# A change to a kernel

A Trainium2 kernel in Tile. Each change is traced through the code before it is run; then its result is given, and at the end why.

## The inputs

From the reference program:

~~~python
D_MODEL = 1024
BATCH = 1
SEQ = 256
DEPTH = 2
HEAD_DIM = 64
NSA_HEADS = 8
NSA_GROUPS = 2
CMP_BLOCK = 32
CMP_STRIDE = 16
CMP_HIDDEN = 256
SEL_BLOCK = 64
SEL_TOPK = 8
NSA_WINDOW = 512
SWA_HEADS = 8
SWA_GROUPS = 2
SWA_WINDOW = 128
FOX_HEADS = 8
FOX_GATE_BIAS = 3.0
Q_BLOCK = 128
REL_BUCKETS = 32
REL_MAX_DIST = 128
D_FF = 2816
N_BRANCH = 3
LN_EPS = 1e-5
DN_ALPHA = (2 * DEPTH) ** 0.25
DN_BETA = (8 * DEPTH) ** -0.25
W_A = NSA_HEADS * HEAD_DIM
KV_A = NSA_GROUPS * HEAD_DIM
W_B = SWA_HEADS * HEAD_DIM
KV_B = SWA_GROUPS * HEAD_DIM
W_C = FOX_HEADS * HEAD_DIM
D_IN = W_A + 6 * KV_A + 3 * NSA_HEADS + W_B + 2 * KV_B + 3 * W_C + FOX_HEADS
N_MIXERS = 2
SSD_D_INNER = 2 * D_MODEL
SSD_HEAD_DIM = 64
SSD_N_HEADS = SSD_D_INNER // SSD_HEAD_DIM
SSD_N_GROUPS = 4
SSD_HEADS_PER_GROUP = SSD_N_HEADS // SSD_N_GROUPS
SSD_D_STATE = 128
SSD_D_CONV = 4
SSD_CHUNK = 128
SSD_CONV_DIM = SSD_D_INNER + 2 * SSD_N_GROUPS * SSD_D_STATE
ATT_HEAD_DIM = 64
ROPE_THETA = 500000.0
def setup_inputs(seed=0):
    out = dict(first_inputs(seed))
    for name, value in second_inputs(seed + 1).items():
        if name != "x":
            out[name + "_2"] = value
    return out
def setup_inputs(seed=0):
    import zlib
    import numpy as np
    out = dict(_drawn_inputs(seed))
    spreads = {}
    factors = {'cmp_pe_k': 28.302,
     'cmp_pe_v': 5.167,
     'swa_sinks': 7.675,
     'fox_b_f': 39.64,
     'b_gate': 51.826,
     'ssd_conv_b_2': 3.151,
     'ssd_d_2': 30.103,
     'ssd_norm_w_2': 5.033,
     'moe_b_router_group_2': 18.366,
     'moe_b_router_expert_2': 6.492}
    for name, (base, spread) in spreads.items():
        noise = np.random.default_rng([zlib.crc32(name.encode()), seed]).standard_normal(out[name].shape)
        drawn = base * np.exp(spread * noise) if base else spread * noise
        out[name] = jnp.asarray(drawn.astype(out[name].dtype))
    for name, factor in factors.items():
        out[name] = (out[name] * factor).astype(out[name].dtype)
    return out
~~~

## The kernel

This version passes the check below. Parts that the changes do not touch are left out, as marked.

~~~python
import math
from contextlib import ExitStack, contextmanager
import numpy as np
import concourse.bass as bass
import concourse.tile as tile
from concourse import mybir
from concourse._compat import with_exitstack
F32 = mybir.dt.float32
F32R = mybir.dt.float32r
I32 = mybir.dt.int32
AF = mybir.ActivationFunctionType
ALU = mybir.AluOpType
AX = mybir.AxisListType
PSUM = bass.MemoryType.PSUM
D = 1024
# ... lines 16 to 22 stand in the diff
TAIL = 4
MTAIL = 4
SC2 = 2
DTAIL = 2
W2 = 4
F = 2816
DEPTH = 2
ALPHA = float((2 * DEPTH) ** 0.25)
LN_EPS = 1e-5
RMS_EPS = 1e-5
NEG = -1e30
TWO_PI = (6.28125, 0.0019350051879882812, 3.0199159819e-07)
PI_DOWN = 3.1415925
@with_exitstack
def tile_stack(ctx: ExitStack, tc: tile.TileContext, a: dict, out: bass.AP):
    nc = tc.nc
    def pool(name, bufs, space=bass.MemoryType.SB, side=None):
# ... lines 40 to 44 left out
    def raw_tile(shape, name="w"):
        return wraw.tile(shape, F32, tag="w", name=name)
    behind = {}
    order = mybir.DependencyInfo(mybir.DependencyClass.NoSync, mybir.DependencyReason.DATA)
    def split_tile(shape):
        t = whl.tile([128, 2] + list(shape[1:]), F32R, tag="w8", name="whl")
        return t[:, 0], t[:, 1]
    def follow(x, *before):
        for y in before:
            if y is not None:
# ... lines 55 to 65 left out
    def split(w, shape):
        hi, lo = split_tile(shape)
        after_norm(nc.scalar.activation(out=hi, in_=w, func=AF.Copy),
                   nc.vector.tensor_tensor(out=lo, in0=w, in1=hi.bitcast(F32), op=ALU.subtract))
        return hi, lo
    def xh(c, t=None):
        return X["h"][:, :, c, :] if t is None else X["h"][:, t, c, :]
    def xl(c, t=None):
        return X["l"][:, :, c, :] if t is None else X["l"][:, t, c, :]
    def acc_half(accs, t, wh, wl, mh, ml, first, last):
        for hf in range(2):
            hs = slice(hf * 512, (hf + 1) * 512)
            mm3(accs[t][hf], mh[:, t * 128:(t + 1) * 128], ml[:, t * 128:(t + 1) * 128], wh[:, hs], wl[:, hs], first=first, last=last, skip=True)
    def acc_second(accs, c, n, wh, wl, mh, ml):
        for t in range(2):
            acc_half(accs, t, wh, wl, mh, ml, first=(c == 0), last=(c == n - 1))
    def acc_tiles(p, name, tags=None):
        return [[p.tile([128, 512], F32, tag=(tags or name) + str(2 * t + hf), name=f"{name}{2 * t + hf}") for hf in range(2)] for t in range(2)]
    def tail_half(accs, ks):
        def f(t):
            ts = slice(t * 128, (t + 1) * 128)
            for hf in range(2):
                hs = slice(hf * 512, (hf + 1) * 512)
                for n, (wh, wl, mh, ml) in enumerate(ks):
                    mm3(accs[t][hf], mh[:, ts], ml[:, ts], wh[:, hs], wl[:, hs], first=False, last=(n == len(ks) - 1), skip=True)
        return f
    def project_group(tiles, ws):
        for c in range(KC):
            for i, (wh, wl, n) in enumerate(ws):
                mm3(tiles[i // 2][0:n, i % 2, :], wh[:, c], wl[:, c], xh(c), xl(c),
                    first=(c == 0 and i % 2 == 0), last=(c == KC - 1), skip=True)
        return [tiles[i // 2][:, i % 2, :] for i in range(len(ws))]
    def load_cols(src, c0, n=256):
        t = raw_tile([128, KC, n])
        behind["load"] = nc.sync.dma_start(out=t, in_=src[:, c0:c0 + n].rearrange("(c p) m -> p c m", p=128))
        return t
    def load_rows(src, r0, n=2):
        t = raw_tile([128, n, D])
        nc.sync.dma_start(out=t, in_=src[r0 * 128:(r0 + n) * 128, :].rearrange("(c p) m -> p c m", p=128))
        return t
    def mm3(o, wh, wl, xh, xl, first, last, skip=False):
        nc.tensor.matmul(out=o, lhsT=wh, rhs=xh, start=first, stop=False, skip_group_check=skip)
        nc.tensor.matmul(out=o, lhsT=wh, rhs=xl, start=False, stop=False, skip_group_check=skip)
        return nc.tensor.matmul(out=o, lhsT=wl, rhs=xh, start=False, stop=last, skip_group_check=skip)
# ... lines 110 to 112 left out
    nc.vector.memset(ones, 1.0 / D)
# ... lines 114 to 121 left out
    def load_params(pp, pq):
        rows = []
        for name, pat in prow:
            ap = a[name].rearrange(pat, p=128)
            rows.append((name, ap, ap.shape[0]))
        base = 0
        stage = []
        for i in range(2):
            t = pp.tile([128, 128], F32, tag="prow", name=f"prow{i}")
            nc.vector.memset(t, 0.0)
            stage.append(t)
# ... lines 133 to 151 left out
    X = {}
    def x_tile(key, shape=(128, 2, KC, 128), dtype=F32R):
        return xp.tile(list(shape), dtype, tag="x" + key, name="x" + key)
    X["k"] = xp.tile([128, 2, D], F32, tag="xk", name="xk")
    def new_x():
        X["h"], X["l"] = x_tile("h"), x_tile("l")
    def turn_x(trp, t, hf, src, tag):
        ps = trp.tile([128, 4, 128], F32, tag=tag, name="xps")
        for c in range(4):
            nc.tensor.transpose(ps[:, c, :], src[:, c * 128:(c + 1) * 128], ident)
        cs = slice(hf * 4, hf * 4 + 4)
        return (nc.scalar.activation(out=X["h"][:, t, cs, :], in_=ps, func=AF.Copy),
                nc.vector.tensor_tensor(out=X["l"][:, t, cs, :], in0=ps, in1=X["h"][:, t, cs, :].bitcast(F32), op=ALU.subtract))
    last_tanh = []
    def tanh(out, in_, **kw):
        last_tanh[:-3] = []
        last_tanh.append(nc.scalar.activation(out=out, in_=in_, func=AF.Tanh, **kw))
# ... lines 169 to 172 left out
    def warm(out, n, after):
        for _ in range(n):
            x = nc.tensor.matmul(out=out, lhsT=ones, rhs=ones.unsqueeze(1).to_broadcast([128, 2, 128]), start=True, stop=True,
                                 skip_group_check=True)
            tc.add_manual_dep(x.ins, after.ins.name, order, reason="clock")
    def spread(ap):
        return ap.unsqueeze(0).to_broadcast([128, ap.shape[0]])
    def by_rows(ap):
        return ap.rearrange("p (k f) -> p f k", k=4)
    def finish(accs, last, scale, g, b, trp, tag="tr", room=None, dealt=False, was_dealt=False, write=None, loaded=False, before=(None, None)):
        behind["act0"], behind["dve0"] = before
        with pool(name="lnt", bufs=2) as tmp, ExitStack() as own:
            if room is not None:
                room = own.enter_context(pool(name="lnr", bufs=1, side=room))
                gb = room.tile([128, 2, D], F32, name="gb")
                r = room.tile([128, 2, D], F32, name="lnx")
            else:
                gb = raw_tile([128, 2, D], "gb")
                r = X["k"]
            for i, p in enumerate((g, b)):
# ... lines 193 to 197 left out
            if write is None:
# ... lines 199 to 207 left out
            def summed(t, hf):
                hs = slice(hf * 512, (hf + 1) * 512)
                k, z = X["k"][:, t, hs], r[:, t, hs]
                if was_dealt:
                    dve(V.scalar_tensor_tensor(out=flat(z), in0=by_rows(k), scalar=ALPHA * scale, in1=flat(accs[t][hf]), op0=ALU.mult, op1=ALU.add))
                else:
                    dve(V.scalar_tensor_tensor(out=z, in0=k, scalar=ALPHA * scale, in1=accs[t][hf], op0=ALU.mult, op1=ALU.add))
                dve(V.bn_stats(out=sm[t][0][:, hf * 6:hf * 6 + 6], in_=z))
            def centred(t):
# ... lines 217 to 223 left out
                for hf in range(2):
                    hs = slice(hf * 512, (hf + 1) * 512)
                    dve(V.scalar_tensor_tensor(out=r[:, t, hs], in0=r[:, t, hs], scalar=mv[:, 0:1], in1=gb[:, 0, hs], op0=ALU.subtract, op1=ALU.mult))
# ... lines 227 to 229 left out
            def scaled(t, hf):
                hs = slice(hf * 512, (hf + 1) * 512)
                y, bias, rs = r[:, t, hs], gb[:, 1, hs], sm[t][2]
                k = y if write is not None else X["k"][:, t, hs]
# ... lines 234 to 237 left out
                if write is not None:
# ... lines 239 to 246 left out
            if write is None:
# ... lines 248 to 252 left out
            if write is None:
# ... lines 254 to 262 left out
    def ffn(w1, w2, g, b, setup=None):
        NG = F // 256
        with pool(name="accps", bufs=1, space=PSUM) as aps, pool(name="gups", bufs=1, space=PSUM) as gps, \
                pool(name="trps", bufs=2, space=PSUM) as trp, pool(name="ffnt", bufs=2) as tmp:
            if setup is not None:
                setup = setup(trp)
            raw, hs, marked = {}, {}, []
            def load(G):
                for q in range(2):
                    t = raw_tile([128, 4, 2, 256])
                    for i in range(2):
                        c0 = i * F + G * 256
                        nc.sync.dma_start(out=t[:, :, i, :], in_=w1[q * 512:(q + 1) * 512, c0:c0 + 256].rearrange("(c p) m -> p c m", p=128))
                    raw[G, q] = t
                raw[G, 2] = load_rows(w2, 2 * G)
            def gate_up(G):
# ... lines 279 to 282 left out
                ws = []
                for k in range(0, KC, 2):
                    w = raw[G, k // 4][:, k % 4:k % 4 + 2].rearrange("p c i m -> p c (i m)")
                    hi, lo = split(w, [128, 2, 512])
                    ws += [(hi[:, i, :], lo[:, i, :]) for i in range(2)]
                turns = [(k, t) for t in range(2) for k in range(KC)] if G == 0 else [(k, t) for k in range(KC) for t in range(2)]
                for k, t in turns:
                    mm3(gu[:, t, :], xh(k, t), xl(k, t), *ws[k], first=(k == 0), last=(k == KC - 1), skip=True)
# ... lines 291 to 297 left out
            def turned(G, e):
                ps = trp.tile([128, 2, S], F32, tag="tr", name="hT")
# ... lines 300 to 303 left out
                hl = tmp.tile([128, 2, S], F32R, tag="hlo", name="hlo", bufs=3)
# ... lines 305 to 308 left out
            def down(G):
                hh, hl = hs.pop(G)
                return [split(raw[G, 2][:, j, :], [128, D]) + (hh[:, j, :], hl[:, j, :]) for j in range(2)]
            load(0)
            for G in range(NG):
# ... lines 314 to 324 left out
                if G == 1:
                    two = [aps.tile([128, 2, 512], F32, tag=f"acc{t}", name=f"acc{t}") for t in range(2)]
                    accs = [[a_[:, hf, :] for hf in range(2)] for a_ in two]
# ... lines 328 to 369 left out
    def setup_mix(pp, pq):
# ... lines 371 to 397 left out
        ps = pq.tile([16, TW], F32, tag="tr", name="ptr")
# ... lines 399 to 405 left out
        ts = [bias_tile(pp, h, nc.gpsimd, 8) for h in range(8)]
# ... lines 407 to 411 left out
    def token_mix(l):
        w_in, w_gate, w_out = a["w_in"][l], a["w_gate"][l], a["w_out"][l]
        with ExitStack() as st:
# ... lines 415 to 420 left out
            pop = st2.enter_context(pool(name="pop", bufs=2, space=PSUM))
            def load(src, c0, n=256):
                t = raw_tile([128, KC, n])
                nc.sync.dma_start(out=t, in_=src[:, c0:c0 + n].rearrange("(c p) m -> p c m", p=128))
                return t
# ... lines 426 to 468 left out
            def branch_gate(r):
                gt = ap_.tile([128, 2, D], F32, tag="gt", name="gt", bufs=1)
                for hf in range(2):
# ... lines 472 to 474 left out
                    ws = []
# ... lines 476 to 489 left out
            def branch_out(r, w, pair, oh, ol, gt, done=None):
                for q in range(2):
                    t = raw_tile([128, 4, 512])
                    cs = slice(q * 512, q * 512 + 512)
# ... lines 494 to 498 left out
                    ws = []
# ... lines 500 to 503 left out
                    for i in range(2):
                        ts = slice(i * 128, (i + 1) * 128)
# ... lines 506 to 515 left out
            gt = branch_gate(0)
            t = load(w_in, 512)
            ws = []
# ... lines 519 to 523 left out
            for n, ps in enumerate(project_group([pps.tile([128, 2, S], F32, tag="pp", name="pp") for _ in range(2)], ws)):
# ... lines 525 to 531 left out
            def compress_load(i, nm):
                w1 = a[f"cmp_{nm}_w1"][l].rearrange("(h i d) m -> h d i m", h=2, d=64)
                ts = []
# ... lines 535 to 542 left out
            def compress(i, ts):
                hp4 = scp.tile([128, 256], F32, tag="sc", name="hid4")
                for k in range(16):
                    o = k % 4 * 32
                    nc.tensor.matmul(out=hp4[o:o + 32], lhsT=blk[:, i, k, :], rhs=ts[k // 8][:, k % 8, :], start=(k < 4), stop=(k >= 12),
                                     skip_group_check=True, tile_position=(0, o))
# ... lines 549 to 562 left out
                hT = wk.tile([128, 2, 2, 4, 32], F32, tag="hidT", name="hidT", bufs=1)
# ... lines 564 to 568 left out
            ts, w2 = compress_load(0, "k")
            hT = compress(0, ts)
# ... lines 571 to 589 left out
            ts, w2 = compress_load(1, "v")
            hT = compress(1, ts)
# ... lines 592 to 623 left out
                s = wk.tile([128, 2, 4, 32], F32, tag="cs", name="cs", bufs=1)
# ... lines 625 to 719 left out
            gt = branch_gate(1)
# ... lines 721 to 753 left out
            gt = branch_gate(2)
# ... lines 755 to 757 left out
            accs = acc_tiles(acp, "macc")
            mh = [ap_.tile([128, 4, S], F32R, tag=k, name="mh", bufs=n) for k, n in (("q", 2), ("ka", 1))]
            ml = [ap_.tile([128, 4, S], F32R, tag=k, name="ml", bufs=n) for k, n in (("q", 2), ("kb", 1))]
            def done(q, t):
# ... lines 762 to 764 left out
                ts = slice(t * 128, (t + 1) * 128)
# ... lines 766 to 777 left out
    DI, HS, GS = 2048, 32, 4
# ... lines 779 to 795 left out
        ps = pp.tile([128, S], F32, tag="pp", name="pp")
# ... lines 797 to 808 left out
    def ssd(g, b):
        w_in, w_out = a["ssd_w_in_2"][0], a["ssd_w_out_2"][0]
        with ExitStack() as st:
# ... lines 812 to 832 left out
            ts = [load_cols(w_in, DI + 2048 + i * 256) for i in range(2)]
            early = [acp.tile([128, 2, S], F32, tag=f"sacc{i}", name="early") for i in range(2)]
            for c, ps in enumerate(project_group(early, [cols(t, k * 128) for t in ts for k in range(2)])):
                conv(ps, 16 + c, bc[:, 0, c, :])
            t = raw_tile([128, KC, 32])
# ... lines 838 to 850 left out
            nc.vector.tensor_tensor(out=da, in0=dt, in1=arow.unsqueeze(1).to_broadcast([128, 2, HS]), op=ALU.mult)
# ... lines 852 to 855 left out
            nc.tensor.matmul(out=ps, lhsT=da[:, 0, :], rhs=tri, start=True, stop=False, skip_group_check=True)
            nc.tensor.matmul(out=ps[:, 128:256], lhsT=da[:, 1, :], rhs=tri[:, 0:128], start=False, stop=True, skip_group_check=True)
# ... lines 858 to 860 left out
            cs = big.tile([128, 2, HS], F32, name="cs")
# ... lines 862 to 865 left out
            nc.vector.tensor_copy(out=cs, in_=ps)
# ... lines 867 to 881 left out
            def mix(j, xs, csb, y):
                e = wk.tile([128, 2, 384], F32, tag="e", name="e")
                for k in range(2):
                    h = 2 * j + k
                    nc.scalar.activation(out=e[:, k, 0:256], in_=csb[:, h % 4, :], func=AF.Relu, bias=cs[:, 0, h:h + 1], scale=-1.0)
                    nc.scalar.activation(out=e[:, k, 256:384], in_=csb[:, h % 4, 128:256], func=AF.Relu, bias=cs[:, 1, h:h + 1], scale=-1.0)
                nc.scalar.activation(out=e, in_=e, func=AF.Exp, scale=-1.0)
                nc.vector.tensor_tensor(out=e, in0=e, in1=cbm[:, j // 4, :].unsqueeze(1).to_broadcast([128, 2, 384]), op=ALU.mult)
# ... lines 890 to 893 left out
                nc.vector.tensor_tensor(out=xr, in0=pt.rearrange("p i (h d) -> p i h d", h=2),
                                        in1=dth[:, :, 2 * j:2 * j + 2].unsqueeze(3).to_broadcast([128, 2, 2, 64]), op=ALU.mult)
                yp = yps.tile([128, S], F32, tag="y", name="yp")
                for part in range(2):
                    for k in range(2):
                        o = yp[k * 64:k * 64 + 64]
                        if part == 0:
                            nc.tensor.matmul(out=o, lhsT=xr[:, 0, k, :], rhs=e[:, k, 0:256], start=True, stop=False, skip_group_check=True)
                        else:
                            nc.tensor.matmul(out=o[:, 128:256], lhsT=xr[:, 1, k, :], rhs=e[:, k, 256:384], start=False, stop=True,
                                             skip_group_check=True)
                nc.vector.scalar_tensor_tensor(out=y, in0=xs, scalar=dcol[:, j:j + 1], in1=yp, op0=ALU.mult, op1=ALU.add)
            accs = acc_tiles(acp, "sacc")
            parts = {}
            rows = {}
            def normed(k, y):
# ... lines 910 to 914 left out
                ms = late.tile([128, S], F32, tag="ms", name="ms", bufs=1)
                nc.vector.tensor_scalar(out=ms, in0=ps, scalar1=2.0, scalar2=None, op0=ALU.mult)
                rs = rsqrt_tile(late, ms, eps_r)
                for j in range(4):
                    nc.vector.scalar_tensor_tensor(out=y[:, j, :], in0=y[:, j, :], scalar=col("ssd_norm_w_2", 4 * k + j), in1=rs,
                                                   op0=ALU.mult, op1=ALU.mult)
                    yh = late.tile([128, S], F32R, tag="yh", name="yh", bufs=5 + TAIL)
                    yl = late.tile([128, S], F32R, tag="yl", name="yl", bufs=5 + TAIL)
                    nc.scalar.activation(out=yh, in_=y[:, j, :], func=AF.Copy)
                    nc.vector.tensor_tensor(out=yl, in0=y[:, j, :], in1=yh.bitcast(F32), op=ALU.subtract)
                    parts[4 * k + j] = (yh, yl)
            def out_w(j):
                if j % 2 == 0:
                    rows[0] = load_rows(w_out, j)
                return split(rows[0][:, j % 2, :], [128, D]) + parts.pop(j)
            for k in range(GS):
                y = late.tile([128, 4, S], F32, tag="yg", name="yg")
                for i in range(2):
                    csb = wk.tile([128, 4, S], F32, tag="csb", name="csb")
                    p = 2 * k + i
                    nc.scalar.dma_start(out=csb, in_=csd[4 * p:4 * p + 4, :].unsqueeze(0).to_broadcast([128, 4, S]))
                    tx = load_cols(w_in, DI + p * 256)
                    if p == 4:
                        behind["early"] = behind["load"]
                    tz = load_cols(w_in, p * 256)
                    for c in range(2):
# ... lines 941 to 950 left out
                        if 0 < k < 3:
                            acc_second(accs, j - 4, 16, *out_w(j - 4))
# ... lines 953 to 955 left out
            for j in range(8, 16 - TAIL):
                acc_second(accs, j, 16, *out_w(j))
# ... lines 958 to 961 left out
            finish(accs, tail_half(accs, tail), 1.0, g, b, trp, room="left", dealt=True, loaded=True)
    def dilated(g_, b_):
        wq, wo = a["attn_w_qkv_2"][0], a["attn_w_o_2"][0]
        with ExitStack() as st:
# ... lines 966 to 974 left out
            pop = st2.enter_context(pool(name="pop", bufs=1, space=PSUM))
# ... lines 976 to 982 left out
            nc.scalar.dma_start(out=pi, in_=a["positions_2"].to_broadcast([128, S]))
# ... lines 984 to 988 left out
            nc.vector.tensor_scalar(out=kk, in0=kk, scalar1=12582912.0, scalar2=None, op0=ALU.subtract)
# ... lines 990 to 1004 left out
            def load128(c0):
                t = raw_tile([128, KC, 128])
                behind["load"] = nc.sync.dma_start(out=t, in_=wq[:, c0:c0 + 128].rearrange("(c p) m -> p c m", p=128))
                return t
            def rope(ps, scale, dst=None, kz=None):
                f = wk.tile([128, S], F32, tag="rf", name="rf")
                nc.scalar.activation(out=f, in_=ps, func=AF.Copy, scale=scale)
# ... lines 1012 to 1016 left out
                if dst is not None:
                    nc.vector.tensor_tensor(out=dst, in0=f, in1=t, op=ALU.add)
                else:
                    for k in range(2):
                        pr = slice(k * 64, k * 64 + 64)
                        nc.vector.tensor_tensor(out=kz[pr, k, :], in0=f[pr], in1=t[pr], op=ALU.add)
            kzs = []
            for i in range(6):
# ... lines 1025 to 1027 left out
                kzs.append(kz)
            def heads(j):
                qs, ks, vs = [], [], []
                for p in range(3):
                    c0 = p * 1536 + j * 128
                    if j == 2 and p == 0:
                        behind["early"] = behind["load"]
# ... lines 1035 to 1040 left out
                    nc.scalar.activation(out=f, in_=ps, func=AF.Copy)
# ... lines 1042 to 1046 left out
                    qs.append(q)
                    ks.append(kz)
                    vs.append(v)
                return qs, ks, vs
            def attention(j, qs, ks, vs, scp, ptp, pop):
                pts = []
                for k in range(2):
                    m = wk.tile([128, 16], F32, tag="m", name="m")
                    ss = []
                    for p in range(3):
# ... lines 1057 to 1060 left out
                        for i, (sl, bs) in enumerate(((slice(0, 128), masks[:, p, 128:256]), (slice(128, 384), masks[:, p, :]))):
# ... lines 1062 to 1064 left out
                        ss.append(s)
                    for p in range(3):
                        for i, sl in enumerate((slice(0, 128), slice(128, 384))):
# ... lines 1068 to 1073 left out
                    for p in range(3):
                        for i, sl in enumerate((slice(0, 128), slice(128, 384))):
# ... lines 1076 to 1080 left out
                        nc.scalar.activation(out=pT, in_=pt, func=AF.Copy)
                        js.append(pT)
                    pts.append(js)
                po = pop.tile([128, S], F32, tag="po", name="po")
                for p in range(3):
                    for part in range(2):
                        for k in range(2):
                            o = po[k * 64:k * 64 + 64]
                            v = vs[p][:, part, k * 64:k * 64 + 64]
                            if part == 0:
                                nc.tensor.matmul(out=o, lhsT=v, rhs=pts[k][p][:, 0:256], start=(p == 0), stop=False, skip_group_check=True)
                            else:
                                nc.tensor.matmul(out=o[:, 128:256], lhsT=v, rhs=pts[k][p][:, 256:384], start=False, stop=(p == 2),
                                                 skip_group_check=True)
                nc.scalar.activation(out=oh[:, j, :], in_=po, func=AF.Copy)
                nc.vector.tensor_tensor(out=ol[:, j, :], in0=po, in1=oh[:, j, :].bitcast(F32), op=ALU.subtract)
            for j in range(3):
                attention(j, *heads(j), scp, ptp, pop)
# ... lines 1099 to 1101 left out
            acp = st.enter_context(pool(name="dacc", bufs=1, space=PSUM))
            accs = acc_tiles(acp, "dacc")
            with pool(name="scp2", bufs=SC2, space=PSUM) as scp, pool(name="ptp2", bufs=3 - SC2, space=PSUM) as ptp, \
                    pool(name="pop2", bufs=1, space=PSUM) as pop:
                rows = {}
                def out_w(j):
                    if j % 2 == 0:
                        rows[0] = load_rows(wo, j)
                    return split(rows[0][:, j % 2, :], [128, D]) + (oh[:, j, :], ol[:, j, :])
                attention(3, *parts, scp, ptp, pop)
                for j in range(4 - DTAIL):
                    acc_second(accs, j, 4, *out_w(j))
                ops = [out_w(j) for j in range(4 - DTAIL, 4)]
            st3.close()
# ... lines 1116 to 1122 stand in the diff
    rb = const.tile([128, DEPTH, 36], F32, name="rb")
    def setup_moe():
        nc.gpsimd.dma_start(out=iota, in_=a["c_iota"])
        for l in range(DEPTH):
            for h in range(2):
                nc.gpsimd.dma_start(out=rw[:, l, h * 4:h * 4 + 4, 0:4], in_=a["moe_w_router_group_2"][l][h * 512:(h + 1) * 512, :].rearrange("(p k) m -> p k m", k=4))
                nc.gpsimd.dma_start(out=rw[:, l, h * 4:h * 4 + 4, 4:36], in_=a["moe_w_router_expert_2"][l][h * 512:(h + 1) * 512, :].rearrange("(p k) m -> p k m", k=4))
            nc.gpsimd.dma_start(out=rb[:, l, 0:4], in_=spread(a["moe_b_router_group_2"][l]))
            nc.gpsimd.dma_start(out=rb[:, l, 4:36], in_=spread(a["moe_b_router_expert_2"][l]))
        yield
    def router_parts(rp, l):
        rs = rp.tile([128, KC, 72], F32R, name="rs")
        follow(nc.scalar.activation(out=rs[:, :, 0:36], in_=rw[:, l], func=AF.Copy), behind["act"])
        follow(nc.vector.tensor_tensor(out=rs[:, :, 36:72], in0=rw[:, l], in1=rs[:, :, 0:36].bitcast(F32), op=ALU.subtract), behind["dve"])
        return rs
    def moe(l, g_, b_, rs, write=False):
        w_g, w_u, w_d = a["moe_w_gate_2"][l], a["moe_w_up_2"][l], a["moe_w_down_2"][l]
        with ExitStack() as st:
            acp = st.enter_context(pool(name="eacc", bufs=1, space=PSUM))
            accs = acc_tiles(acp, "eacc")
# ... lines 1143 to 1145 left out
            mp = st3.enter_context(pool(name="em", bufs=2, space=PSUM))
            st4 = st.enter_context(ExitStack())
            ahead = [st4.enter_context(pool(name=f"ahead{i}", bufs=1)) for i in range(AHEAD)]
            gup = st4.enter_context(pool(name="egu", bufs=1, space=PSUM))
            def T(shape, name, dtype=F32):
                return rt.tile(shape, dtype, name=name)
            turn = [-1]
            slots = [(s[0], int(s[1:] or 0)) for s in ORDER[l].split()]
            pt = mp.tile([128, 2, 72], F32, tag="m", name="lgp")
            for t in range(2):
                for c in range(KC):
                    nc.tensor.matmul(out=pt[:, t, :], lhsT=xh(c, t), rhs=rs[:, c, :], start=(c == 0 and t == 0), stop=False, skip_group_check=True)
                    nc.tensor.matmul(out=pt[:, t, 0:36], lhsT=xl(c, t), rhs=rs[:, c, 0:36], start=False, stop=(c == KC - 1 and t == 1), skip_group_check=True)
# ... lines 1159 to 1161 left out
            nc.vector.tensor_tensor(out=lo, in0=pt[:, :, 36:72], in1=rb[:, l, :].unsqueeze(1).to_broadcast([128, 2, 36]), op=ALU.add)
# ... lines 1163 to 1169 left out
                nc.vector.tensor_copy(out=f, in_=ix)
                return v, f
            gv, gi = top(lg[:, :, 0:8], "g")
            far = T([128, 2, 4], "far")
            for i in range(2):
                nc.vector.tensor_scalar(out=far[:, i, :], in0=iota[:, 0:4], scalar1=gi[:, i, 0:1], scalar2=-3.0e38,
                                        op0=ALU.not_equal, op1=ALU.mult)
            lm = T([128, 2, NE], "lm")
            nc.vector.tensor_tensor(out=lm.rearrange("p i (g j) -> p i g j", g=4), in0=lg[:, :, 8:40].rearrange("p i (g j) -> p i g j", g=4),
                                    in1=far.unsqueeze(3).to_broadcast([128, 2, 4, 8]), op=ALU.add)
            ev, ei = top(lm, "e")
            mk = T([128, 2, NE], "mk")
            for i in range(2):
# ... lines 1183 to 1189 stand in the diff
            nc.tensor.matmul(out=ps[:, 1, :], lhsT=tri[:, 0:128], rhs=mk[:, 1, :], start=True, stop=False)
            nc.tensor.matmul(out=ps[:, 1, :], lhsT=allones, rhs=mk[:, 0, :], start=False, stop=True)
            nc.tensor.matmul(out=ps[:, 2, :], lhsT=allones, rhs=mk[:, 0, :], start=True, stop=False)
            x = nc.tensor.matmul(out=ps[:, 2, :], lhsT=allones, rhs=mk[:, 1, :], start=False, stop=True)
            warm(gup.tile([128, HID], F32, tag="u", name="idle")[:, 0:256], W2, x)
            rk = T([128, 2, NE], "rk")
            nc.vector.tensor_tensor(out=rk, in0=ps[:, 0:2, :], in1=mk, op=ALU.mult)
            nc.vector.tensor_scalar(out=rk, in0=rk, scalar1=-1.0, scalar2=None, op0=ALU.add)
            gt = T([128, 2, NE], "gt")
            def weights():
                ge = T([128, 2, 4], "ge")
                nc.vector.tensor_tensor(out=ge, in0=lg[:, :, 0:4], in1=gv[:, :, 0:1].to_broadcast([128, 2, 4]), op=ALU.subtract)
                nc.scalar.activation(out=ge, in_=ge, func=AF.Exp)
                gw = T([128, 2], "gw")
                nc.vector.reduce_sum(out=gw, in_=ge, axis=AX.X)
                nc.vector.reciprocal(out=gw, in_=gw)
                w2 = T([128, 2, 2], "w2")
                nc.vector.tensor_tensor(out=w2, in0=ev[:, :, 0:2], in1=ev[:, :, 0:1].to_broadcast([128, 2, 2]), op=ALU.subtract)
                nc.scalar.activation(out=w2, in_=w2, func=AF.Exp)
                wsum = T([128, 2], "wsum")
                nc.vector.reduce_sum(out=wsum, in_=w2, axis=AX.X)
                nc.vector.reciprocal(out=wsum, in_=wsum)
                nc.vector.tensor_tensor(out=wsum, in0=wsum, in1=gw, op=ALU.mult)
                nc.vector.tensor_tensor(out=w2, in0=w2, in1=wsum.unsqueeze(2).to_broadcast([128, 2, 2]), op=ALU.mult)
                g1 = T([128, 2, NE], "g1")
                for i in range(2):
                    for k, g in enumerate((gt, g1)):
                        nc.vector.tensor_scalar(out=g[:, i, :], in0=iota[:, 0:NE], scalar1=ei[:, i, k:k + 1], scalar2=w2[:, i, k:k + 1],
                                                op0=ALU.is_equal, op1=ALU.mult)
                nc.vector.tensor_tensor(out=gt, in0=gt, in1=g1, op=ALU.add)
# ... lines 1220 to 1223 left out
            gtb = T([128, 2, 8], "gtb")
            def beyond():
                nov = T([128, NE], "nov")
                fst = T([128, NE], "fst")
                nc.vector.tensor_scalar(out=nov, in0=cnt, scalar1=float(CAP), scalar2=None, op0=ALU.is_gt)
                for k in (2, 3):
                    nc.vector.scalar_tensor_tensor(out=nov, in0=cnt, scalar=float(k * CAP), in1=nov, op0=ALU.is_gt, op1=ALU.add)
# ... lines 1231 to 1233 left out
                nc.vector.tensor_tensor(out=fst, in0=fst, in1=nov, op=ALU.subtract)
# ... lines 1235 to 1237 left out
                ibv = iota[:, 0:NOV].unsqueeze(2).to_broadcast(bs)
                nc.vector.tensor_tensor(out=s2, in0=ibv, in1=fst.unsqueeze(1).to_broadcast(bs), op=ALU.subtract)
                nc.vector.tensor_scalar(out=sel, in0=s2, scalar1=0.0, scalar2=None, op0=ALU.is_ge)
                lt2 = T([128, NOV, NE], "lt2")
                nc.vector.tensor_tensor(out=lt2, in0=s2, in1=nov.unsqueeze(1).to_broadcast(bs), op=ALU.is_lt)
                nc.vector.tensor_tensor(out=sel, in0=sel, in1=lt2, op=ALU.mult)
                nc.vector.tensor_scalar(out=s2, in0=s2, scalar1=float(CAP), scalar2=float(CAP), op0=ALU.mult, op1=ALU.add)
                nc.vector.tensor_tensor(out=s2, in0=s2, in1=sel, op=ALU.mult)
                base = T([128, NOV], "base")
                nc.vector.reduce_sum(out=base, in_=s2, axis=AX.X)
                nc.vector.tensor_tensor(out=lt2, in0=sel, in1=iota[:, 0:NE].unsqueeze(1).to_broadcast(bs), op=ALU.mult)
                nc.vector.reduce_sum(out=fb[:, 0:NOV], in_=lt2, axis=AX.X)
                nc.vector.tensor_copy(out=ib, in_=fb[0:1, :])
                nc.vector.memset(rkb, 0.0)
                nc.vector.memset(gtb, 0.0)
                for i in range(2):
                    for src, dst in ((rk, rkb), (gt, gtb)):
                        nc.vector.tensor_tensor(out=lt2, in0=sel, in1=src[:, i, :].unsqueeze(1).to_broadcast(bs), op=ALU.mult)
                        nc.vector.reduce_sum(out=dst[:, i, 0:NOV], in_=lt2, axis=AX.X)
                    nc.vector.tensor_tensor(out=rkb[:, i, 0:NOV], in0=rkb[:, i, 0:NOV], in1=base, op=ALU.subtract)
            done = {}
            def first_copy(k):
                return nc.vector.tensor_copy if k == 0 else (lambda out, in_: nc.scalar.activation(out=out, in_=in_, func=AF.Copy))
            def phase(*ins):
                for x in ins:
                    if done.get("pe") is not None:
# ... lines 1264 to 1287 stand in the diff
                for h in range(2):
                    for w, o in ((wg, gps), (wu, ups)):
                        for c in range(4):
                            for e in range(n):
                                ms.append(nc.tensor.matmul(
                                    out=o[e * CAP:(e + 1) * CAP], lhsT=xg[:, h * 4 + c, e * CAP:(e + 1) * CAP],
                                    rhs=w[e][h][:, c, :], start=(h + c == 0), stop=(h == 1 and c == 3), skip_group_check=True))
                phase(*ms)
# ... lines 1296 to 1303 stand in the diff
                phase(*[nc.tensor.transpose(ht[:, c, 0:P], t[0:P, c // 2 * 256 + c % 2:(c // 2 + 1) * 256:2], ident[0:P, 0:P])
# ... lines 1305 to 1312 stand in the diff
                    for hf, yp in enumerate(yps):
                        for c in (c0, c0 + 1):
                            for e in range(n):
                                ms.append(nc.tensor.matmul(out=yp[e * CAP:(e + 1) * CAP], lhsT=hT[:, c, e * CAP:(e + 1) * CAP],
# ... lines 1317 to 1330 stand in the diff
            def next_tile(shape):
                turn[0] += 1
                kind, i = slots[turn[0] % len(slots)]
                if kind == "r":
                    return raw_tile(shape)
                if kind == "s":
# ... lines 1337 to 1343 stand in the diff
                    wg.append([]), wu.append([]), wd.append([])
                for h in range(2):
                    for k, dst in ((0, wg), (1, wu)):
                        for e, w in enumerate(ws):
                            t = next_tile([128, 4, HID])
                            x = nc.sync.dma_start(out=t, in_=w[k][h * 512:(h + 1) * 512, :].rearrange("(p c) m -> p c m", p=128))
                            if turn[0] < len(slots) and "early" in behind:
                                tc.add_manual_dep(x.ins, behind["early"].ins.name, order, reason="the weights at hand first")
                            dst[e].append(t)
                for h in range(2):
                    for e, w in enumerate(ws):
                        t = next_tile([128, 2, D])
# ... lines 1356 to 1379 stand in the diff
                    with tc.For_i(0, total, 1) as b:
                        ex = nc.sync.value_load(ib[0:1, bass.ds(b, 1)], min_val=0, max_val=NE - 1)
# ... lines 1382 to 1391 stand in the diff
                        done["pe"] = None
                        for f in gather(os, CAP, xg):
                            f()
# ... lines 1395 to 1424 stand in the diff
            finish(accs, combine, 1.0, g_, b_, mp, tag="m", room="left", was_dealt=True, write=out if write else None, before=(done["t"], done["hT"]))
    with pool(name="inps", bufs=4, space=PSUM) as ips:
        new_x()
        table("exp_and_others")
        for t in range(2):
            nc.sync.dma_start(out=X["k"][:, t, :], in_=a["x"][0, t * 128:(t + 1) * 128, :])
        for t in range(2):
            for hf in range(2):
                turn_x(ips, t, hf, X["k"][:, t, hf * 512:(hf + 1) * 512], "tr")
    def setup_all(ips):
        with pool(name="setp", bufs=2) as inp:
            parts = [load_params(inp, ips), setup_mix(inp, ips), setup_ssd(), setup_moe()]
            for k in range(3):
# ... lines 1438 to 1489 left out
def kernel(**inputs):
# ... lines 1491 to 1494 left out
    for name, arr in list((n, inputs[n]) for n in _INS) + list(constants().items()):
        arr = np.ascontiguousarray(arr)
        arrays[f"in_{name}_dram"] = arr
        aps[name] = nc.dram_tensor(f"in_{name}_dram", arr.shape, mybir.dt.from_np(arr.dtype), kind="ExternalInput").ap()
    o = nc.dram_tensor("out_0_dram", (S, D), mybir.dt.from_np(np.dtype("float32")), kind="ExternalOutput").ap()
# ... lines 1500 to 1502 left out
    return np.asarray(r.results[0]["out_0_dram"]).reshape(1, S, D)
~~~

## The check

Each version is built for the chip and then run in the instruction-level simulator with its race detector on. The run must end, and the outputs must be finite and agree with the reference within bounds. A version can fail by a data race, a semaphore race, a deadlock, NaN or inf, wrong values, a read of memory that it has not written, or a refusal by the build. The simulator fills memory that was never written with NaN and refuses most reads of bytes that still belong to an earlier tile. Tile gives a tile its slot at its first write; tiles of one tag take their slots in the order in which the code first writes them, while other ready work may be reordered; a deadlock over slots is found when the kernel is built.

## Change 1, to the kernel above

~~~diff
--- before.py
+++ after.py
@@ -16,7 +16,7 @@
 S = 256
 KC = D // 128
 NRAW = 4
-ORDER = ("a6 r r r r a5 a4 a3 s s s s s s s s a2 a1 a0 x0 x1", "a6 a5 r r r r a4 a3 a2 a1 a0 s s s s s s s s x0 x1")
+ORDER = ("a5 r r r r a4 a3 a2 s s s s s s s s a1 a0", "a5 a4 r r r r a3 a2 a1 a0 s s s s s s s s")
 SETUPG = (2, 5, 8)
 NSPLIT = 8
 AT_HAND = 4
@@ -1116,7 +1116,7 @@
             trp = st.enter_context(pool(name="dtrp", bufs=2, space=PSUM))
             finish(accs, tail_half(accs, ops), 1.0, g_, b_, trp, room="left", dealt=True)
     NE, CAP, HID, NOV = 32, 64, 512, 7
-    AHEAD = 7
+    AHEAD = 6
     U32 = mybir.dt.uint32
     iota = const.tile([128, 64], F32, name="iota")
     rw = const.tile([128, DEPTH, KC, 36], F32, name="rw")
@@ -1183,7 +1183,10 @@
                 a0 = wk.tile([128, NE], F32, tag="a0", name="a0")
                 nc.vector.tensor_scalar(out=a0, in0=iota[:, 0:NE], scalar1=ei[:, i, 0:1], scalar2=None, op0=ALU.is_equal)
                 nc.vector.scalar_tensor_tensor(out=mk[:, i, :], in0=iota[:, 0:NE], scalar=ei[:, i, 1:2], in1=a0, op0=ALU.is_equal, op1=ALU.add)
-            xt = X["k"]
+            xt = [x_tile(k, (128, 2, D)) for k in "hl"]
+            for i in range(2):
+                nc.scalar.activation(out=xt[0][:, i, :], in_=X["k"][:, i, :], func=AF.Copy)
+                nc.gpsimd.tensor_tensor(out=xt[1][:, i, :], in0=X["k"][:, i, :], in1=xt[0][:, i, :].bitcast(F32), op=ALU.subtract)
             ps = mp.tile([128, 3, NE], F32, tag="m", name="rkp")
             allones = tri[:, 128:256]
             nc.tensor.matmul(out=ps[:, 0, :], lhsT=tri[:, 0:128], rhs=mk[:, 0, :], start=True, stop=True)
@@ -1264,24 +1267,29 @@
                         tc.add_manual_dep(x.ins, done["pe"].ins.name, order, reason="phase")
                 done["pe"] = ins[-1]
             def gather(os, P, xg):
-                def half(q):
-                    ps = mp.tile([128, 4, 128], F32, tag="m", name="xgp")
+                def step(q):
+                    ps = mp.tile([128, 2, 256], F32, tag="m", name="xgp")
                     ms = []
-                    for c in range(4):
+                    for c in range(2):
+                        cs = slice((q * 2 + c) * 128, (q * 2 + c + 1) * 128)
                         for i in range(2):
-                            ms.append(nc.tensor.matmul(out=ps[:, c, 0:P], lhsT=xt[:, i, (q * 4 + c) * 128:(q * 4 + c + 1) * 128], rhs=os[i],
-                                                       start=(i == 0), stop=(i == 1)))
+                            for k in range(2):
+                                ms.append(nc.tensor.matmul(out=ps[:, c, 0:P], lhsT=xt[k][:, i, cs], rhs=os[i], start=(i + k == 0), stop=(i + k == 2)))
                     phase(*ms)
-                    first_copy(1 - q)(out=xg[:, q * 4:q * 4 + 4, 0:P], in_=ps[:, :, 0:P])
-                return [lambda q=q: half(q) for q in range(2)]
-            def run(xg, ogs, loads, n, then=()):
+                    first_copy(1 - q % 2)(out=xg[:, q * 2:q * 2 + 2, 0:P], in_=ps[:, :, 0:P])
+                return [lambda q=q: step(q) for q in range(4)]
+            def run(xg, ogs, loads, n, then=((), ())):
                 P = n * CAP
                 wg, wu, wd = loads
-                then = list(then)
                 ogp = mp.tile([128, S], F32, tag="m", name="ogp")
                 phase(*[nc.tensor.transpose(ogp[0:P, i * 128:(i + 1) * 128], ogs[i], ident) for i in range(2)])
-                og = wk.tile([128, S], F32, tag="og", name="og", bufs=1)
+                og = wk.tile([128, S], F32R, tag="og", name="og")
+                ogl = wk.tile([128, S], F32R, tag="ogl", name="ogl")
+                if P < 128:
+                    for x in (og, ogl):
+                        nc.gpsimd.memset(x[P:128], 0.0)
                 nc.scalar.activation(out=og[0:P], in_=ogp[0:P], func=AF.Copy, scale=0.5)
+                nc.vector.scalar_tensor_tensor(out=ogl[0:P], in0=ogp[0:P], scalar=0.5, in1=og[0:P].bitcast(F32), op0=ALU.mult, op1=ALU.subtract)
                 gps = gup.tile([128, HID], F32, tag="g", name="gps")
                 ups = gup.tile([128, HID], F32, tag="u", name="ups")
                 ms = []
@@ -1296,8 +1304,8 @@
                 t = wk.tile([128, HID], F32, tag="t", name="t", bufs=1)
                 tanh(out=t[0:P], in_=gps[0:P], scale=0.5)
                 done["t"] = last_tanh[-1]
-                if then:
-                    then.pop(0)()
+                for f in then[0]:
+                    f()
                 nc.vector.scalar_tensor_tensor(out=t[0:P], in0=t[0:P], scalar=1.0, in1=gps[0:P], op0=ALU.add, op1=ALU.mult)
                 nc.vector.tensor_tensor(out=t[0:P], in0=t[0:P], in1=ups[0:P], op=ALU.mult)
                 ht = mp.tile([128, 4, 128], F32, tag="m", name="htp")
@@ -1305,8 +1313,8 @@
                         for c in range(4)])
                 hT = wk.tile([128, 4, 128], F32, tag="hT", name="hT", bufs=1)
                 done["hT"] = nc.vector.tensor_copy(out=hT[:, :, 0:P], in_=ht[:, :, 0:P])
-                if then:
-                    then.pop(0)()
+                for f in then[1]:
+                    f()
                 yps = [mp.tile([128, 512], F32, tag="m", name="yp") for hf in range(2)]
                 ms = []
                 for c0 in range(0, 4, 2):
@@ -1317,14 +1325,16 @@
                                                            rhs=wd[e][c // 2][:, c % 2, hf * 512:(hf + 1) * 512], start=(c == 0), stop=(c == 3),
                                                            skip_group_check=True))
                 phase(*ms)
-                ys = [wk.tile([128, 512], F32, tag=k, name="y", bufs=1) for k in ("t", "hT")]
+                yh, yl = ([wk.tile([128, 512], F32R, tag=f"{k}{hf}", name=k, bufs=1) for hf in range(2)] for k in ("yh", "yl"))
                 for hf, yp in enumerate(yps):
-                    nc.scalar.activation(out=ys[hf][0:P], in_=yp[0:P], func=AF.Copy)
+                    nc.scalar.activation(out=yh[hf][0:P], in_=yp[0:P], func=AF.Copy)
+                    nc.vector.tensor_tensor(out=yl[hf][0:P], in0=yp[0:P], in1=yh[hf][0:P].bitcast(F32), op=ALU.subtract)
                 first = not done.get("sum")
                 done["sum"] = True
                 def combine(t):
-                    return [nc.tensor.matmul(out=accs[t][hf], lhsT=og[0:P, t * 128:(t + 1) * 128], rhs=ys[hf][0:P], start=first, stop=True,
-                                             skip_group_check=True) for hf in range(2)]
+                    ts = slice(t * 128, (t + 1) * 128)
+                    return [nc.tensor.matmul(out=accs[t][hf], lhsT=w[:, ts], rhs=y[hf], start=(first and n == 0), stop=(n == 2), skip_group_check=True)
+                            for hf in range(2) for n, (w, y) in enumerate(((og, yh), (og, yl), (ogl, yh)))]
                 return combine
             def add(combine):
                 phase(*combine(0), *combine(1))
@@ -1337,7 +1347,7 @@
                     return whl.tile(shape, F32, tag="w8", name="whl")
                 if kind == "a":
                     return ahead[i].tile(shape, F32, tag="a", name="wa")
-                return x_tile("hl"[i], shape, F32)
+                raise ValueError(kind)
             def load(ws):
                 wg, wu, wd = [], [], []
                 for e in ws:
@@ -1356,24 +1366,25 @@
                         nc.sync.dma_start(out=t, in_=w[2][h * 256:(h + 1) * 256, :].rearrange("(p c) m -> p c m", p=128))
                         wd[e].append(t)
                 return wg, wu, wd
-            def places(q):
+            def places(d):
                 os = []
                 for i in range(2):
-                    o = wk.tile([128, 2, CAP], F32, tag=f"ot{i}", name="ot")
-                    nc.vector.tensor_tensor(out=o, in0=iota[:, 0:CAP].unsqueeze(1).to_broadcast([128, 2, CAP]),
-                                            in1=rk[:, i, 2 * q:2 * q + 2].unsqueeze(2).to_broadcast([128, 2, CAP]), op=ALU.is_equal)
+                    o = wk.tile([128, 4, CAP], F32R, tag=f"ot{i}", name="ot")
+                    nc.vector.tensor_tensor(out=o, in0=iota[:, 0:CAP].unsqueeze(1).to_broadcast([128, 4, CAP]),
+                                            in1=rk[:, i, 4 * d:4 * d + 4].unsqueeze(2).to_broadcast([128, 4, CAP]), op=ALU.is_equal)
                     os.append(o)
                 return os
             def weighted(q, os):
                 ogs = []
                 for i, o in enumerate(os):
                     og = wk.tile([128, 2, CAP], F32, tag=f"ogt{i}", name="ogt", bufs=1)
-                    nc.vector.tensor_tensor(out=og, in0=o, in1=gt[:, i, 2 * q:2 * q + 2].unsqueeze(2).to_broadcast([128, 2, CAP]), op=ALU.mult)
+                    nc.vector.tensor_tensor(out=og, in0=o[:, q % 2 * 2:q % 2 * 2 + 2, :].bitcast(F32),
+                                            in1=gt[:, i, 2 * q:2 * q + 2].unsqueeze(2).to_broadcast([128, 2, CAP]), op=ALU.mult)
                     ogs.append(og.rearrange("p e s -> p (e s)"))
                 return ogs
-            def gather_pair(os):
-                xg = wk.tile([128, KC, 128], F32, tag="xg", name="xg", bufs=1)
-                return xg, gather([o.rearrange("p e s -> p (e s)") for o in os], 2 * CAP, xg)
+            def gather_four(os):
+                xg = wk.tile([128, KC, 256], F32, tag="xg", name="xg", bufs=1)
+                return xg, gather([o.rearrange("p e s -> p (e s)") for o in os], 4 * CAP, xg)
             def more():
                 total = nc.values_load(ib[0:1, 7:8], min_val=0, max_val=NOV)
                 with tc.If(total > 0):
@@ -1382,10 +1393,10 @@
                         ld = load([tuple(w[bass.ds(ex, 1)].rearrange("o r m -> (o r) m") for w in (w_g, w_u, w_d))])
                         os, ogs = [], []
                         for i in range(2):
-                            o = wk.tile([128, CAP], F32, tag=f"ot{i}", name="ov")
+                            o = wk.tile([128, CAP], F32R, tag=f"ot{i}", name="ov")
                             og = wk.tile([128, CAP], F32, tag=f"ogt{i}", name="ogv", bufs=1)
                             nc.vector.tensor_scalar(out=o, in0=iota[:, 0:CAP], scalar1=rkb[:, i, bass.ds(b, 1)], scalar2=None, op0=ALU.is_equal)
-                            nc.vector.tensor_scalar(out=og, in0=o, scalar1=gtb[:, i, bass.ds(b, 1)], scalar2=None, op0=ALU.mult)
+                            nc.vector.tensor_scalar(out=og, in0=o.bitcast(F32), scalar1=gtb[:, i, bass.ds(b, 1)], scalar2=None, op0=ALU.mult)
                             os.append(o)
                             ogs.append(og)
                         xg = next_tile([128, KC, 256])
@@ -1395,30 +1406,37 @@
                         add(run(xg, ogs, ld, 1))
                         done["pe"] = None
             NP = NE // 2
+            combine = None
             for q in range(NP):
                 ld = load([(w_g[e], w_u[e], w_d[e]) for e in (2 * q, 2 * q + 1)])
                 if q == 0:
                     os = places(0)
                     weights()
-                    xg, steps = gather_pair(os)
+                    xg, steps = gather_four(os)
                     for f in steps:
                         f()
                 if q == NP - 1:
+                    add(combine)
+                    combine = None
                     more()
                 ogs = weighted(q, os)
-                steps = ()
-                if q < NP - 1:
-                    os = places(q + 1)
-                    hold = {}
-                    def first_half(os=os, hold=hold):
-                        hold["xg"], hold["steps"] = gather_pair(os)
-                        hold["steps"][0]()
-                    steps = (first_half, lambda hold=hold: hold["steps"][1]())
-                combine = run(xg, ogs, ld, 2, steps)
-                if q < NP - 1:
-                    add(combine)
-                if q < NP - 1:
-                    xg = hold["xg"]
+                one, two = [], []
+                if q % 2 == 1 and q < NP - 1:
+                    os = places(q // 2 + 1)
+                    hold = []
+                    def start(os=os, hold=hold):
+                        hold[:] = gather_four(os)
+                        hold[1][0]()
+                    one += [start, lambda hold=hold: hold[1][1]()]
+                    two += [lambda hold=hold: hold[1][2]()]
+                if combine is not None:
+                    one.append(lambda f=combine: phase(*f(0)))
+                    two.append(lambda f=combine: phase(*f(1)))
+                if q % 2 == 1 and q < NP - 1:
+                    two.append(lambda hold=hold: hold[1][3]())
+                combine = run(xg[:, :, q % 2 * 128:], ogs, ld, 2, (one, two))
+                if q % 2 == 1 and q < NP - 1:
+                    xg = hold[0]
                 if q == 1:
                     beyond()
             st4.close()
~~~

### Trace

1. The hunks, in order.
- `ORDER` drops `a6`, `x0`, `x1`; `AHEAD` goes from 7 to 6.
- `xt` becomes two F32R tiles under tags `xh`, `xl`, written by ScalarE and GpSimd from `X["k"]`.
- `gather`: four steps, PSUM tile `[128, 2, 256]` of tag `m`, four matmuls per column block.
- `run`: `og` and new `ogl` are F32R, with a GpSimd memset of `x[P:128]`; `then` is two lists.
- `ys` (tags `t`, `hT`) is replaced by F32R tags `yh0`, `yh1`, `yl0`, `yl1`, bufs=1; `combine` issues three matmuls per half over 128 partitions.
- `next_tile` raises on an unknown kind.
- `places` and `gather_four` work on four experts, `weighted` on two of them; `xg` grows to `[128, KC, 256]`.
- `more`: `ov` is F32R.
- Main loop: `combine` of trip q is deferred into `run` of trip q+1.

2. Slots. Each new `ORDER` string has 6 `a`, 4 `r`, 8 `s` = 18 entries, with indices a0 to a5 matching `AHEAD = 6`. No `x` kind remains, so `raise ValueError` is never reached. One `load` of two experts takes 8 + 4 = 12 tiles; 12 is below 18, so no bufs=1 slot is taken twice inside one load.

3. `xt`. The tiles take the tags of `X["h"]` and `X["l"]`; `[128, 2, 1024]` at 4 bytes is 8192 bytes, equal to `(128, 2, KC, 128)`. The old holders are last read by the router matmuls into `pt`, which the code traces earlier, so their release does not depend on `xt`. GpSimd touches SBUF only here. The passing code writes F32R on ScalarE and VectorE; whether a GpSimd `tensor_tensor` may write F32R, the Trainium skill does not say. This stays an open build risk.

4. `gather` flags. The order is (i,k) = (0,0), (0,1), (1,0), (1,1); `start` is set on the first and `stop=(i + k == 2)` on the last only. Both c blocks lie in one 2 KiB bank (2 × 256 × 4 bytes). The Trainium skill, "PSUM — Partial Sum Buffer", states that a first matmul clears the written-bits of the bank, not the data. Group c=0 is complete before c=1 starts, so its sums survive. `os[i]` has 4 × 64 = 256 columns in the main loop and 64 in `more`, matching `ps[:, c, 0:P]`. Columns covered: q=0 gives 0:256, q=3 gives 768:1024.

5. `xg` with bufs=1. Trip q=0 reads columns 0:128, q=1 reads 128:256 through `xg[:, :, q % 2 * 128:]`. Can the new `xg` be written before the old is released? On odd q, `start` runs from `then[0]`, after the gate and up matmuls, which are the last readers of the old tile. The copy waits on instructions traced earlier, so no cycle forms. At q=15 the guard `q < NP - 1` is false; `places` has run for d = 0 to 7, covering `rk` columns 0:32.

6. Deferred `combine`. In `run(q+1)` the new `og`, `ogl` are written before `combine(q)` reads the old ones. These tiles carry no `bufs`, so they use the `wk` default; the pool line is left out. The removed line gave `og` an explicit `bufs=1`, which points to a default above one. With two slots, `og(q+1)` reuses the slot of `og(q-1)`, whose readers ran in `run(q)`. `yh`, `yl` of trip q+1 are written after `then[1]`, that is after `f(0)` and `f(1)` have both read the old tiles, so one slot is enough. `first` is true for q=0 only, and `start=(first and n == 0)` opens each of the four `accs` banks once. At q=15, `add(combine)` flushes trip 14 before `more()`, and trip 15's `combine` goes to `finish`.

7. The main loop has n=2 and P=128. `yh[hf][0:P]` and `yl[hf][0:P]` then cover every partition, the memset is skipped, and `rhs=y[hf]` reads written bytes only.

8. `more` calls `run(xg, ogs, ld, 1)`, so P=64. The writes are `out=yh[hf][0:P]` and `out=yl[hf][0:P]`, partitions 0 to 63. `og` and `ogl` get partitions 64 to 127 from `nc.gpsimd.memset(x[P:128], 0.0)`. The old `combine` read `rhs=ys[hf][0:P]`; the new one reads `rhs=y[hf]`, all 128 partitions. Who writes `yh[hf][64:128]` under this tile? The memset loop is `for x in (og, ogl)`; no line covers `yh` or `yl`. The tags have bufs=1, so those bytes still hold trip 14's `yh`, `yl`, an earlier tile. The zero rows of `og` would cancel finite stale values, but the simulator refuses a read of bytes that belong to an earlier tile.

9. Is that path executed? It needs `total > 0`, that is some expert with `cnt` above `CAP` = 64. There are 256 × 2 = 512 assignments over 32 experts, a mean of 16. The inputs scale `moe_b_router_group_2` by 18.366 and `moe_b_router_expert_2` by 6.492, which skews the routing. If one group took most tokens, its 8 experts would average up to 64, and the expert bias would push the favoured ones above it. The base scale of the biases is left out, so execution is likely but not shown. If `total` is 0 in both layers, the read never happens.

10. The memset itself. It writes an F32R tile on GpSimd at partitions 64:128, and it is traced at build whatever `total` is. The Trainium skill, "GPSIMD Engine Reference", lists `memset` among the engine's operations and names no dtype rule. Its neighbours on GpSimd are the other memset and the `xt` subtracts, all on separate tiles that Tile orders by dependency.

11. F32R matmuls in `more`. `lhsT=w[:, ts]` is 128 × 128 with a 512-column `rhs`; the gather has 128 rows and 64 columns. Both shapes fit one bank. `o.bitcast(F32)` feeds the VectorE multiply, the transposes of `ogs[i]` stay F32, and 0/1 masks are exact in F32R.

12. Space. `ahead` frees 8192 bytes per partition. Growth, with two slots where no `bufs` is given: `yh`/`yl` 4 × 2048 = 8192; `xg` +4096; `og`/`ogl` 4096 − 1024 = +3072; `ot0`/`ot1` 4096 − 2048 = +2048. That is 17408 − 8192 = +9216 bytes. The total cannot be formed from the printed pools, so a refusal for space remains possible but unshown. PSUM tiles of tag `m` stay at one bank each.

13. Weighing. A build refusal would come first, through space (step 12) or GpSimd writing F32R (steps 3 and 10), but no printed line establishes either. The main loop closes on slots, flags and ordering. The one fault shown by printed lines is step 8: on the first trip of the `For_i` in `more`, the `combine` matmul reads `yh[0][64:128]`, which that tile never wrote. It is certain on every schedule once `total > 0`, which the scaled router biases make likely. The forecast is a refused read of another tile's bytes.

Verdict before the run: it reads memory that it has not written, or goes out of bounds (chance of passing: 22 in 100).

### Result

The version was refused by the build.

~~~text
AssertionError: memset: ap has dtype dt.float32r, which MEMSET cannot write (the compiler back end fails NEFF generation with NCC_IXCG864, an ISA check); memset a float32 bitcast of the access pattern instead, ap.bitcast(dt.float32), which fills it with the constant's float32 bits (a float32r matmul truncates the low 12 mantissa bits of whatever the tile holds)
  line 1467, in tile_stack: moe(l, a["ln_g_2"][l, 1], a["ln_b_2"][l, 1], rs, write=(l == DEPTH - 1))
  line 1421, in moe: more()
  line 1406, in more: add(run(xg, ogs, ld, 1))
  line 1290, in run: nc.gpsimd.memset(x[P:128], 0.0)
~~~

## Trying a fix

Build line 1290 refuses `nc.gpsimd.memset(x[P:128], 0.0)`: `og` and `ogl` became F32R, and `more` calls `run` with n=1, P=64. A float32 bitcast is needed. Two faults wait behind it. The new `rhs=y[hf]` reads 128 rows, but `yh` and `yl` get only `0:P`; zeroing their tails keeps the full-height matmul. Slots also run out: trip 15 loads turns 180 to 191, slots 0 to 11 of 18; `more` loads six, slots 12 to 17. Its `xg` is turn 198, slot 0, `a5`, whose weights are read only by `run` after `more`. The old 21 slots sufficed. That `xg` needs only KC × 64 floats, 2048 bytes, exactly tag `hT`, free from its last reader until the new `hT`.

~~~diff
--- before.py
+++ after.py
@@ -1288,5 +1288,5 @@
                 if P < 128:
                     for x in (og, ogl):
-                        nc.gpsimd.memset(x[P:128], 0.0)
+                        nc.gpsimd.memset(x[P:128].bitcast(F32), 0.0)
                 nc.scalar.activation(out=og[0:P], in_=ogp[0:P], func=AF.Copy, scale=0.5)
                 nc.vector.scalar_tensor_tensor(out=ogl[0:P], in0=ogp[0:P], scalar=0.5, in1=og[0:P].bitcast(F32), op0=ALU.mult, op1=ALU.subtract)
@@ -1328,4 +1328,7 @@
                 yh, yl = ([wk.tile([128, 512], F32R, tag=f"{k}{hf}", name=k, bufs=1) for hf in range(2)] for k in ("yh", "yl"))
                 for hf, yp in enumerate(yps):
+                    if P < 128:
+                        for x in (yh[hf], yl[hf]):
+                            nc.gpsimd.memset(x[P:128].bitcast(F32), 0.0)
                     nc.scalar.activation(out=yh[hf][0:P], in_=yp[0:P], func=AF.Copy)
                     nc.vector.tensor_tensor(out=yl[hf][0:P], in0=yp[0:P], in1=yh[hf][0:P].bitcast(F32), op=ALU.subtract)
@@ -1400,5 +1403,5 @@
                             os.append(o)
                             ogs.append(og)
-                        xg = next_tile([128, KC, 256])
+                        xg = wk.tile([128, KC, CAP], F32, tag="hT", name="xgv", bufs=1)
                         done["pe"] = None
                         for f in gather(os, CAP, xg):
~~~

The bitcast is the form the message asks for, zero bits are valid in F32R, all 128 rows of both operands are written, and `more` needs no nineteenth weight slot. The `hT` tag grows by nothing, and the gate and up matmuls release `xg` before `hT` is written. The main risk left is space: step 12 counts 9216 added bytes against pools that are not all printed. A later check on F32R producers is a smaller one. Chance of passing: 72 in 100.

The patched version was refused by the build.

~~~text
ValueError: Not enough space for pool "ahead5" with 8 kb per partition, max_allocated=0 in MemoryType.SB. There was 4.21875 kb per partition left
  Pool allocated at kernel.py:1148
  line 1522, in kernel: tile_stack(tc, aps, o)
~~~

### A second try, on top of the first

The first try got past the memset refusal; another fault now shows, hidden until pools were placed. Pool `ahead5`, last of `AHEAD = 6`, needs 8 KiB with 4.21875 KiB left: 3.78125 KiB, or 3872 bytes, short. The change freed one `ahead` pool but grew `xg`, `og`, `ogl`, `ot` and added four y tags, 8192 bytes. The old `ys` lay in tags `t` and `hT`. The deferred combine stopped that: in the next `run`, `t` is written before `f(0)` and `hT` before `f(1)`. Running both halves after the gate and up matmuls, before `tanh`, lets `yh` take those tags again, saving 4096 bytes independent of the pool's left-out default. Dropping `a5` instead leaves 17 slots, where trip 15 and `more` need 18.

~~~diff
--- before.py
+++ after.py
@@ -1279,5 +1279,5 @@
                     first_copy(1 - q % 2)(out=xg[:, q * 2:q * 2 + 2, 0:P], in_=ps[:, :, 0:P])
                 return [lambda q=q: step(q) for q in range(4)]
-            def run(xg, ogs, loads, n, then=((), ())):
+            def run(xg, ogs, loads, n, then=((), (), ())):
                 P = n * CAP
                 wg, wu, wd = loads
@@ -1302,8 +1302,10 @@
                                     rhs=w[e][h][:, c, :], start=(h + c == 0), stop=(h == 1 and c == 3), skip_group_check=True))
                 phase(*ms)
+                for f in then[0]:
+                    f()
                 t = wk.tile([128, HID], F32, tag="t", name="t", bufs=1)
                 tanh(out=t[0:P], in_=gps[0:P], scale=0.5)
                 done["t"] = last_tanh[-1]
-                for f in then[0]:
+                for f in then[1]:
                     f()
                 nc.vector.scalar_tensor_tensor(out=t[0:P], in0=t[0:P], scalar=1.0, in1=gps[0:P], op0=ALU.add, op1=ALU.mult)
@@ -1314,5 +1316,5 @@
                 hT = wk.tile([128, 4, 128], F32, tag="hT", name="hT", bufs=1)
                 done["hT"] = nc.vector.tensor_copy(out=hT[:, :, 0:P], in_=ht[:, :, 0:P])
-                for f in then[1]:
+                for f in then[2]:
                     f()
                 yps = [mp.tile([128, 512], F32, tag="m", name="yp") for hf in range(2)]
@@ -1326,5 +1328,6 @@
                                                            skip_group_check=True))
                 phase(*ms)
-                yh, yl = ([wk.tile([128, 512], F32R, tag=f"{k}{hf}", name=k, bufs=1) for hf in range(2)] for k in ("yh", "yl"))
+                yh = [wk.tile([128, 512], F32R, tag=k, name="yh", bufs=1) for k in ("t", "hT")]
+                yl = [wk.tile([128, 512], F32R, tag=f"yl{hf}", name="yl", bufs=1) for hf in range(2)]
                 for hf, yp in enumerate(yps):
                     if P < 128:
@@ -1424,5 +1427,5 @@
                     more()
                 ogs = weighted(q, os)
-                one, two = [], []
+                early, one, two = [], [], []
                 if q % 2 == 1 and q < NP - 1:
                     os = places(q // 2 + 1)
@@ -1434,9 +1437,8 @@
                     two += [lambda hold=hold: hold[1][2]()]
                 if combine is not None:
-                    one.append(lambda f=combine: phase(*f(0)))
-                    two.append(lambda f=combine: phase(*f(1)))
+                    early.append(lambda f=combine: phase(*f(0), *f(1)))
                 if q % 2 == 1 and q < NP - 1:
                     two.append(lambda hold=hold: hold[1][3]())
-                combine = run(xg[:, :, q % 2 * 128:], ogs, ld, 2, (one, two))
+                combine = run(xg[:, :, q % 2 * 128:], ogs, ld, 2, (early, one, two))
                 if q % 2 == 1 and q < NP - 1:
                     xg = hold[0]
~~~

Two tags of 2048 bytes go, so 4.21875 KiB becomes 8.21875 KiB and `ahead5` fits with 224 bytes over. Each new `t` and `hT` waits only for combine matmuls traced earlier, and `more` starts after trip 14 has been added, so no slot cycle forms. The margin is thin: a fuller layout in the other layer would refuse again, and `og` with a likely default of two slots must hold across the deferral. Chance of passing: 73 in 100.

The patched version passed the check.

The pass confirms that the bitcast memsets build and that the pools now fit; the patched version was not run on a chip. It cures the fault but gives up spreading the combine halves around `tanh` and `hT`. No run tested the zeroed tails or the new `xg` tile alone, and whether `total` exceeded 0 in the run that passed is not printed. The default slot count of `wk`, on which the deferred reads of `og` lean, is also in a left-out line. "waits only for combine matmuls" is false: the VectorE subtract also reads `yh`, and in `more` the gate and up matmuls read `hT`'s earlier holder.

## Why change 1 failed

The deciding rule comes from the build's message and is worded by dtype, not by engine: MEMSET cannot write a `float32r` access pattern, and the cure it names is a `float32` bitcast of that pattern. The body of `tc.If(total > 0)` is traced at build whatever `total` later is. Before the change these lines were protected because `og` was F32, no memset touched it, and `combine` read `rhs=ys[hf][0:P]`.

The second run adds a rule of space: pools open together must fit in one partition's bytes, whatever their tags do later. Two tiles may share the one slot of a tag only where no use of the first waits for the second. Tracing every use of the first before the first write of the second secures this where no slot of another tag makes such a use wait for a later read, and where no `tc.If` or loop that writes the second also uses a first tile written ahead of it, which is how the old `ys` fitted into `t` and `hT`. In the deferred form `f(0)` and `f(1)` each read both `y` halves, and `phase` orders `f(1)` behind the transposes of the new `t`, so sharing `t` there would have closed a cycle.

On a chip. The build refuses this version, so no program exists and nothing reaches a chip.

The trace in hindsight. Step 10 stood on the failing line and noted that it "writes an F32R tile on GpSimd" and "is traced at build whatever `total` is". It did not ask which dtypes MEMSET can write. Step 13 set the memset aside with "no printed line establishes either" and ranked above it a run-time read that needs `total > 0`.

The printed code gave a warning: no printed memset before the change has a declared F32R target. The line was new in dtype, certain to be built, and earlier than any run.

Step 8 is sound as a reading of the code, though no run isolated it. The risk in step 3, GpSimd `tensor_tensor` into F32R, did not come true for the check: the patched version keeps that line and passed. Step 12 was right to leave space open, and the second message showed that this risk was real.

Step 2 counted one `load` alone, so step 13's "The main loop closes on slots" is not established: trip 15's weights stay live across `more()`, and together they take 19 turns on 18 entries. For the same reason step 13 is wrong to call step 8 "The one fault shown by printed lines". No build reached a report of that conflict before `xg` was moved.

To carry over. When a change retypes tiles to F32R, list every instruction that writes them, including those inside `tc.If` or `For_i` bodies, which are built even if never executed. A memset cannot take the F32R pattern itself, and a `bitcast(F32)` view of it builds. An unprecedented writer of that dtype ranks ahead of a data-dependent run-time fault. Then count slots over every load that is live together, and keep an open space total as a live risk.
